# Transformer layer with sparse attention, state-space mixer and feed-forward blocks

A Trainium2 kernel in Tile, and a series of changes to it. Each change is traced through the code, then its result is given.

The kernel holds 272 token columns per half, 256 prompt and 16 sample, in eight 128-row chunks, each as a high and a low part (`XH`, `XL`), and every `gemm` sums three products of such parts in PSUM. `mix` projects the normalised input, runs compressed, selected and window attention beside a chunked state-space scan, and sums both with the residual in its output loop; `ffn` does the gated feed-forward work. A `Norm` stores chunks unnormalised, accumulates sums in `accS` and `accQ`, and applies `rstd` and `nmr` later. TensorE does the matmuls, ScalarE and VectorE read PSUM, GpSimd takes part of the SBUF arithmetic, and weights stream in by DMA. The framework derives all semaphores from tile accesses, gives a slot at the first write, and releases a tile only after all its accessors.

## The inputs

The reference program's inputs, by name, type and shape:

~~~text
x_prompt: float32 [1, 512, 1024]
x_sample: float32 [8, 4, 1024]
cache_k_cmp: float32 [1, 80, 128, 2, 64]
cache_v_cmp: float32 [1, 80, 128, 2, 64]
cache_k_slc: float32 [1, 80, 128, 2, 64]
cache_v_slc: float32 [1, 80, 128, 2, 64]
cache_k_win: float32 [1, 8, 512, 2, 64]
cache_v_win: float32 [1, 8, 512, 2, 64]
state_ssm: float32 [1, 8, 8, 64, 64]
state_conv: float32 [1, 8, 3, 768]
page_table: int32 [8, 8]
w_in: float32 [1, 1024, 2592]
b_gate: float32 [1, 24]
conv_w: float32 [1, 4, 768]
conv_b: float32 [1, 768]
dt_bias: float32 [1, 8]
a_log: float32 [1, 8]
d_skip: float32 [1, 8]
ssm_norm_w: float32 [1, 512]
cmp_k_w1: float32 [1, 32, 64, 128]
cmp_k_w2: float32 [1, 128, 64]
cmp_k_pe: float32 [1, 32, 64]
cmp_v_w1: float32 [1, 32, 64, 128]
cmp_v_w2: float32 [1, 128, 64]
cmp_v_pe: float32 [1, 32, 64]
w_out: float32 [1, 1024, 1024]
ln1_g: float32 [1, 1024]
ln1_b: float32 [1, 1024]
ln2_g: float32 [1, 1024]
ln2_b: float32 [1, 1024]
ln3_g: float32 [1, 1024]
ln3_b: float32 [1, 1024]
ffn1_w_gate: float32 [1, 1024, 2816]
ffn1_w_up: float32 [1, 1024, 2816]
ffn1_w_down: float32 [1, 2816, 1024]
ffn2_w_gate: float32 [1, 1024, 2816]
ffn2_w_up: float32 [1, 1024, 2816]
ffn2_w_down: float32 [1, 2816, 1024]
~~~

## The kernel

This version passes the check below. Parts that the changes do not touch are left out, as marked.

~~~python
import math
from contextlib import ExitStack
from itertools import chain, count
import numpy as np
import concourse.bass as bass
import concourse.tile as tile
from concourse import mybir
from concourse._compat import with_exitstack
import concourse._compat as _compat
def _warn_once_fixed(msg, *args, **kwargs):
    kwargs.pop("level", None)
_compat.warn_once_per_call_stack = _warn_once_fixed
_compat.log.warn_once_per_call_stack = _warn_once_fixed
try:
    bass.log.warn_once_per_call_stack = _warn_once_fixed
except Exception:
    pass
F32 = mybir.dt.float32
F32R = mybir.dt.float32r
BF = mybir.dt.bfloat16
I32 = mybir.dt.int32
AF = mybir.ActivationFunctionType
OP = mybir.AluOpType
AX = mybir.AxisListType
HP, HS = 256, 16
HT = HP + HS
D, KD = 1024, 8
DFF, KF = 2816, 22
ALPHA = 2.0 ** 0.25
LN_EPS = 1e-5
NEG = -1e30
NPAGE = 80
GELU_C = math.sqrt(2.0 / math.pi)
# ... lines 34 to 43 left out
    def rows(a):
        o = np.zeros((128, a.shape[1]))
        o[: a.shape[0]] = a
        return o
# ... lines 48 to 98 left out
C_OFF, C_ARR = _consts()
P_COLS = [("g1", 8), ("b1", 8), ("g2", 8), ("b2", 8), ("g3", 8), ("b3", 8), ("cw", 24), ("cb", 6),
          ("dsk", 4), ("nw", 4), ("bgate", 24), ("dtb", 8), ("alog", 8), ("pe", 32), ("w2", 128)]
P_OFF = {}
# ... lines 103 to 106 left out
P_N = _n
IN_TILES = ["kc", "vc", "ks", "kw", "vs", "vw", "q0", "q1", "q2", "q3",
# ... lines 109 to 112 left out
IN_COL = {"kc": 1800, "vc": 1928, "ks": 2056, "vs": 2184, "kw": 2312, "vw": 2440}
# ... lines 114 to 118 left out
class Weights:
    def __init__(self, nc, pool, units, dma, ahead):
        self.nc, self.pool, self.units, self.dma, self.n = nc, pool, units, dma, 0
        self.raw, self.raws = [], None
        self.ahead = ahead
    def fetch(self, ap):
        _, nk, m = ap.shape
        raw = self.raws[0].tile([128, 8, 128], F32, name="w_raw", bufs=self.raws[1])
        self.dma.dma_start(raw[:, :nk, :m], ap)
        return raw
    def load(self):
        self.raw.append(self.fetch(self.units[self.n + len(self.raw)]))
    def get(self, pool=None):
        nc, ap = self.nc, self.units[self.n]
        hi, lo = ((pool or self.pool).tile([128, 8, 128], F32R, name=n, bufs=1 if pool else 3) for n in ("w_hi", "w_lo"))
        if isinstance(ap, str):
            self.n += 1
            _, nk, m = self.ahead.units[ap].shape
            for t, src in zip((hi, lo), self.ahead.parts[ap]):
                self.dma.dma_start(t.bitcast(F32)[:, :nk, :m], src[:, :nk, :m])
            return hi, lo
        if not self.raw:
            self.load()
        raw = self.raw.pop(0)
        self.n += 1
        _, nk, m = ap.shape
        nc.scalar.activation(hi[:, :nk, :m], raw[:, :nk, :m], AF.Copy)
        nc.vector.tensor_tensor(lo[:, :nk, :m], raw[:, :nk, :m], hi.bitcast(F32)[:, :nk, :m], op=OP.subtract)
        return hi, lo
class Ahead:
    def __init__(self, nc, pool, units):
        self.nc, self.units = nc, units
        self.parts = {n: [pool.tile([128, 8, 128], F32, name=f"{p}_{n}") for p in ("high", "rest")] for n in units}
    def run(self, W, pool):
# ... lines 153 to 155 left out
        for i, n in enumerate(names):
            _, nk, m = self.units[n].shape
            hi = pool.tile([128, 8, 128], F32R, name="a_hi", bufs=2)
# ... lines 159 to 167 left out
def step_kernel(ctx, tc, I, O, stop=99):
    nc = tc.nc
    MUL, ADD, SUB, MAX = OP.mult, OP.add, OP.subtract, OP.max
    PS = bass.MemoryType.PSUM
    keep = ctx.enter_context(tc.tile_pool(name="keep", bufs=1))
    wpool = ctx.enter_context(tc.tile_pool(name="wpool", bufs=3))
    def f32(t):
        return t.bitcast(F32)
    def cst(tile_, k, eng=nc.sync, rows=128):
        a, b = C_OFF[k]
        eng.dma_start(tile_[:rows], I["cst"][:rows, a:b])
    def split(hi, lo, src):
        nc.scalar.activation(hi, src, AF.Copy)
        nc.vector.tensor_tensor(lo, src, f32(hi), op=SUB)
    def pcol(k):
        a, b = P_OFF[k]
        return par[:, a:b]
    par = keep.tile([128, P_N], F32, name="par")
    ident = keep.tile([128, 128], F32, name="ident")
    ones = keep.tile([128, 128], F32, name="ones")
    eps1 = keep.tile([128, 1], F32, name="eps1")
    eps4 = keep.tile([128, 1], F32, name="eps4")
    XH, XL = [None] * KD, [None] * KD
    def new_x(d):
        XH[d] = keep.tile([128, 2, HT + 2], F32R, name=f"XH{d}", tag=f"XH{d}")
        XL[d] = keep.tile([128, 2, HT + 2], F32R, name=f"XL{d}", tag=f"XL{d}")
    units = []
    def ffn_units(n):
        for f in range(KF):
            units.extend([I["wg" + n][f], I["wu" + n][f]])
        for d in range(KD):
            units.extend([I["wd" + n][d][:, k0:min(k0 + 8, KF)] for k0 in (0, 8, 16)])
# ... lines 200 to 202 left out
    def unit(name, ap):
        named[name] = ap
        units.append(name)
# ... lines 206 to 223 left out
    ahead = Ahead(nc, ctx.enter_context(tc.tile_pool(name="rests", bufs=1, space=bass.MemoryType.DRAM)), named)
    W = Weights(nc, wpool, units, nc.sync, ahead)
    raw1 = ExitStack()
    W.raws = raw1.enter_context(tc.tile_pool(name="raw1", bufs=1)), 4
    with tc.tile_pool(name="xload", bufs=1) as xp:
# ... lines 229 to 233 left out
        for h in range(2):
            for a in range(2):
                xr = xp.tile([128, 4, HT], F32, name=f"xr{h}{a}")
# ... lines 237 to 245 left out
    def gemm(ps, wt, rhs, nk, k0=0, start=True, stop=True, m=128):
        hi, lo = wt
        rh, rl = rhs
        for k in range(nk):
            b = start and k == 0
            e = stop and k == nk - 1
            nc.tensor.matmul(ps, hi[:, k, :m], rh(k0 + k), start=b, stop=False)
            nc.tensor.matmul(ps, hi[:, k, :m], rl(k0 + k), start=False, stop=False)
            nc.tensor.matmul(ps, lo[:, k, :m], rh(k0 + k), start=False, stop=e)
    def xcols(h, wide):
        n = HT + 2 if (wide and h == 0) else HT
        return (lambda k: XH[k][:, h, :n]), (lambda k: XL[k][:, h, :n]), n
    def padd(out, a, b):
        nc.gpsimd.tensor_tensor(out, a, b, op=ADD)
    def pmul(out, a, b):
        nc.gpsimd.tensor_tensor(out, a, b, op=MUL)
    class Norm:
        def __init__(self, pool, g, b, n, eps, to_x=True, sums=nc.gpsimd):
# ... lines 264 to 266 left out
            self.m0 = pool.tile([128, 2, HT], F32, name="ln_m0")
            self.accS = keep.tile([128, 2, HT], F32, name=f"accS{n}", tag="accS")
            self.accQ = keep.tile([128, 2, HT], F32, name=f"accQ{n}", tag="accQ")
            self.y, self.rest = [], []
            self.extra_done = False
            if to_x:
                a = P_OFF[f"g{n}"][0]
                gb = par[:, a:a + 2 * KD].rearrange("p (i d) -> p i d", i=2)
                self.gb = [pool.tile([128, 2, KD], F32R, name=f"ln_gb{i}") for i in range(2)]
                split(*self.gb, gb)
        def mean0(self, s, bank):
            for h in range(2):
                pm = bank(0)
                nc.tensor.matmul(pm[:, :HT], ones, s[:, h], start=True, stop=True)
                nc.scalar.activation(self.m0[:, h], pm[:, :HT], AF.Copy, scale=1.0 / 128)
        def tile(self, d, s, pool, h=slice(0, 2), src=None):
            last = d == KD - 1
            q = pool.tile([128, 2, HT], F32, name="ln_q", bufs=2)
            if h.start == 0:
                if self.to_x:
                    new_x(d)
                else:
                    self.y.append(keep.tile([128, 2, HT], F32, name=f"y{d}", tag=f"XH{d}"))
            eng = nc.vector if last else self.sums
            if src is None:
                nc.vector.tensor_tensor(s[:, h], s[:, h], self.m0[:, h], op=SUB)
            else:
                for i in range(h.start, h.stop):
                    nc.vector.tensor_tensor(s[:, i], src[i], self.m0[:, i], op=SUB)
            nc.scalar.activation(q[:, h], s[:, h], AF.Square)
            if self.to_x:
                nc.scalar.activation(XH[d][:, h, :HT], s[:, h], AF.Identity, scale=self.g[:, d:d + 1])
                nc.vector.scalar_tensor_tensor(XL[d][:, h, :HT], s[:, h], self.g[:, d:d + 1],
                                               f32(XH[d])[:, h, :HT], op0=MUL, op1=SUB)
            else:
                nc.vector.tensor_scalar(self.y[d][:, h], s[:, h], self.g[:, d:d + 1], None, op0=MUL)
            for acc, v in ((self.accS, s), (self.accQ, q)):
                if last and not self.to_x:
                    self.rest.append(v[:, h.start])
                elif d == 0:
                    nc.vector.tensor_copy(acc[:, h], v[:, h])
                else:
                    eng.tensor_tensor(acc[:, h], v[:, h], acc[:, h], op=ADD)
            if self.to_x and h.start == 0:
                for t, part in zip((XH[d], XL[d]), self.gb):
                    nc.scalar.activation(t[:, 0, HT:], part[:, :, d], AF.Copy)
        def stats(self, pool, bank, halves=(0, 1)):
            if 0 in halves:
                self.rstd = keep.tile([128, 2, HT], F32, name=f"rstd{self.n}", tag="rstd")
                self.nmr = keep.tile([128, 2, HT], F32, name=f"nmr{self.n}", tag="nmr")
            for h in halves:
# ... lines 318 to 323 left out
                mq = pool.tile([128, 2, HT], F32, name="ln_mq", bufs=1)
                nc.scalar.activation(mq[:, 1], pm, AF.Square, scale=1.0 / D)
                nc.scalar.activation(mq[:, 0], pm, AF.Copy, scale=1.0 / D)
                v = pool.tile([128, 2, HT], F32, name="ln_v", bufs=1)
# ... lines 328 to 337 left out
        def fold(self, ps, h, cw, out, pool):
            m = cw.shape[0]
            if h == 0:
                nc.vector.tensor_copy(cw, ps[:m, HT:HT + 2])
            t = pool.tile([128, HT], F32, name="fold_t", bufs=2)
            nc.vector.tensor_tensor(t[:m], ps[:m, :HT], self.rstd[:m, h], op=MUL)
            nc.vector.scalar_tensor_tensor(out, self.nmr[:m, h], cw[:, 0:1], t[:m], op0=MUL, op1=ADD)
        def value(self, d, out, pool):
            u = pool.tile([128, 2, HT], F32, name="val_u", bufs=2)
            nc.scalar.activation(u, self.nmr, AF.Identity, scale=self.g[:, d:d + 1], bias=self.b[:, d:d + 1])
            padd(out, f32(XH[d])[:, :, :HT], f32(XL[d])[:, :, :HT])
            pmul(out, out, self.rstd)
            padd(out, out, u)
    def ffn(pre, post, last, pp):
        turn = count()
        def mm_bank():
            tag, bufs = (("sc", 3), ("mm", 2), ("mm", 2), ("sc", 3), ("sc", 3), ("tp", 2), ("tp", 2))[next(turn) % 7]
            return pp.tile([128, 512], F32, name="mm", tag=tag, bufs=bufs)
        def st_bank(i):
            return mm_bank() if i else pp.tile([128, 512], F32, name="ln_ps", tag="pv", bufs=1)
        with tc.tile_pool(name="ffn", bufs=1) as fp:
            hH = fp.tile([128, KF, 2, HT], F32R, name="hH")
            hL = fp.tile([128, KF, 2, HT], F32R, name="hL")
# ... lines 361 to 365 left out
            with tc.tile_pool(name="ffn_g", bufs=1) as gp:
                for f in range(KF):
# ... lines 368 to 370 left out
                    for which in range(2):
                        wt = W.get()
                        cw = gp.tile([128, 2], F32, name="cw", bufs=4)
                        for h in range(2):
# ... lines 375 to 381 left out
                            else:
                                src = gp.tile([128, HT], F32, name="fold_o", bufs=2)
                                pre.fold(ps, h, cw, src, gp)
                            if which == 0:
                                sg[h] = gp.tile([128, HT], F32, name="sg", bufs=3)
# ... lines 387 to 390 left out
                            else:
                                hf = gp.tile([128, HT], F32, name="hf", bufs=2)
# ... lines 393 to 397 left out
            with tc.tile_pool(name="ffn_d", bufs=1) as dp:
                nrm = Norm(dp, *post, eps4, to_x=not last)
                tab = dp.tile([128, 1], F32, name="tab")
                nc.scalar.activation(tab, f32(hH)[:, KF - 1, 1, 0:1], AF.Sqrt, scale=0.0, bias=eps1)
                for d in range(KD):
                    for _ in range(3 if d == 0 else 2):
                        next(side, None)
                    t = dp.tile([128, 2, HT], F32, name="res", bufs=2)
# ... lines 406 to 411 left out
                    def down(i, h):
                        gemm(ps[h][:, :HT], wts[i], (lambda k: hH[:, k, h], lambda k: hL[:, k, h]),
                             min(8, KF - 8 * i), 8 * i, start=i == 0, stop=i == 2)
                    def residual(h):
                        nc.vector.scalar_tensor_tensor(t[:, h], t[:, h], 2.0 * ALPHA, ps[h][:, :HT],
                                                       op0=MUL, op1=ADD)
                    if d < KD - 1:
# ... lines 419 to 425 left out
                        nrm.tile(d, t, dp)
                    else:
                        for h in range(2):
# ... lines 429 to 431 left out
                            nrm.tile(d, t, dp, slice(h, h + 1))
                            if last:
                                nrm.stats(dp, st_bank, (h,))
                                for e in range(KD):
                                    u = dp.tile([128, HT], F32, name="fin_u", bufs=6)
# ... lines 437 to 443 left out
    ptab = keep.tile([1, 64], I32, name="ptab")
    nc.gpsimd.dma_start(ptab, bass.AP(tensor=I["ptab"].tensor, offset=I["ptab"].offset, ap=[[64, 1], [1, 64]]))
    pp_all = ctx.enter_context(tc.tile_pool(name="psum", bufs=1, space=PS))
# ... lines 447 to 450 left out
    def rope_swap(dst, src):
        for q in range(4):
            o, i = slice(q * 32, q * 32 + 32), slice((q ^ 1) * 32, (q ^ 1) * 32 + 32)
            if q % 2:
                nc.scalar.activation(dst[o], src[i], AF.Copy)
            else:
                nc.vector.tensor_copy(dst[o], src[i])
    def gelu2(x, pool, n):
        p = x.shape[0]
        a = pool.tile([128, n], F32, name="ge_a", bufs=1)
        nc.scalar.activation(a[:p], x, AF.Square)
        nc.vector.tensor_scalar(a[:p], a[:p], 0.044715, 1.0, op0=MUL, op1=ADD)
        nc.vector.tensor_tensor(a[:p], a[:p], x, op=MUL)
        nc.scalar.activation(a[:p], a[:p], AF.Tanh, scale=GELU_C)
        nc.vector.scalar_tensor_tensor(a[:p], a[:p], 1.0, x, op0=ADD, op1=MUL)
        return a
    def mix(n1):
        class S:
            pass
        def pool(es, name, **kw):
            return es.enter_context(tc.tile_pool(name=name, bufs=1, **kw))
        with ExitStack() as es:
            pp = pp_all
            mp = pool(es, "mix")
            S.G = mp.tile([128, 5, 24], F32, name="G")
            S.dt = mp.tile([128, 5, 8], F32, name="dt")
            S.dta = mp.tile([128, 5, 8], F32, name="dta")
            S.qbd = mp.tile([128, 2, 4, 32], F32, name="qbd")
            S.newk = mp.tile([128, 2, 2, HS], F32, name="newk")
            S.vcat = mp.tile([128, 2, 2, HS], F32, name="vcat")
            S.peb = mp.tile([128, 2], F32, name="peb")
            S.zero = mp.tile([128, 1], F32, name="zero")
            n1.sd = keep.tile([128, 2, HT], F32, name="sd")
            S.add, S.gb = mp.tile([128, 2, HT], F32R, name="add"), mp.tile([128, 2, 128], F32R, name="gb")
            S.idr = mp.tile([128, 128], F32R, name="idr")
            nc.scalar.activation(S.idr, ident, AF.Copy)
            S.kcT = mp.tile([128, 8, 64], F32, name="kcT")
            S.vcS = mp.tile([128, 4, 128], F32, name="vcS")
            S.triu = mp.tile([128, 128], F32, name="triu")
# ... lines 490 to 493 left out
            S.QS = pool(es, "mix_o").tile([128, 8, 2, HT], F32R, name="QS")
            S.oH, S.oL = (S.QS.rearrange("p (k i) h c -> p i k h c", i=2)[:, i] for i in range(2))
            S.vrow = mp.tile([128, 8], I32, name="vrow")
            vrf = mp.tile([128, 9], F32, name="vrf")
# ... lines 498 to 502 left out
            with ExitStack() as ea:
                ap = pool(ea, "att", side="right")
                S.K = ap.tile([128, 2, 2, 2, 512], F32R, name="K")
                S.Kc = ap.tile([128, 2, 2, 32], F32R, name="Kc")
                S.V = ap.tile([128, 2, 4, 2, 64], F32, name="V")
                S.Vc = ap.tile([32, 2, 64], F32, name="Vc")
                S.mk = ap.tile([128, 4, 2, 32], BF, name="mk_c")
                S.md = ap.tile([128, 128], BF, name="mk_d")
                S.idb = ap.tile([128, 128], BF, name="idb")
                S.anyc = ap.tile([128, 4], F32, name="anyc")
# ... lines 513 to 515 left out
                cst(S.anyc, "anyc")
                nc.vector.tensor_copy(S.idb, ident)
                with ExitStack() as e:
                    ec, S.more = ExitStack(), None
                    steps = {"k": compress_sample(S, pool(ec, "mixk"), pp)}
                    with ExitStack() as e0:
                        kvq = proj_kvq(n1, S, pool(e0, "mixa"), pp)
                        for step in T0_ORDER:
                            next(steps.get(step, kvq))
                    if stop <= 1.2:
                        return
                    with ExitStack() as e0:
                        residual_rows(n1, S, pool(e0, "mixg"), pp)
                    steps["p"] = attend_prompt(S, pool(e, "mixb", side="right"), pp)
                    S.more = pool(ec, "mixr", side="right")
                    for step in T1_ORDER:
                        if step == "x" and "x" not in steps:
                            ec.close()
                            xp_ = pool(es, "mix_x")
                            S.xs = xp_.tile([128, 6, 512], F32, name="xs")
                            S.xq = xp_.tile([128, 6, 32], F32, name="xq")
# ... lines 537 to 541 left out
            S.z = pool(es, "mix_z").tile([128, 4, 2, HT], F32, name="z")
            with ExitStack() as e:
                gp = pool(e, "mixc")
                steps.update(c=ssd_prompt(S, gp, pp), s=ssd_sample(S, gp, pp))
                for step in T2_ORDER:
# ... lines 547 to 550 left out
                    else:
                        h = int(step[1])
                        if h == 0:
                            t = [S.pages.tile([128, 7, HT], F32R, name="m", tag="pg", bufs=3) for _ in range(3)]
# ... lines 555 to 558 left out
                        for k in range(4):
                            hi, lo = parts[h][0][k], parts[h][1][k]
                            nw = pcol("nw")[:, k:k + 1]
                            nc.scalar.activation(hi, S.z[:, k, h], AF.Identity, scale=nw)
                            nc.vector.scalar_tensor_tensor(lo, S.z[:, k, h], nw, f32(hi), op0=MUL, op1=SUB)
            if stop <= 1.5:
                return
            with ExitStack() as e:
                gp = pool(e, "mixf")
                n2 = Norm(gp, pcol("g2"), pcol("b2"), 2, eps1, sums=nc.vector)
                n2.eps_col = n1.sd
                nc.scalar.activation(n1.sd, n1.sd, AF.Square, scale=math.sqrt(LN_EPS) / ALPHA)
                acc, wts = {}, {}
                def attention(d):
                    wts[d] = W.get()
                    tag, bufs = (("mm", 2), ("tp", 2), ("sc", 3))[d % 3]
                    acc[d] = [pp.tile([128, 512], F32, name="acc", tag=tag, bufs=bufs) for h in range(2)]
                    r = slice(d % 4 * 32, d % 4 * 32 + 32)
                    for h in range(2):
                        ps = acc[d][h][:, :HT]
                        for i, x in enumerate((XH, XL)):
                            nc.tensor.matmul(ps, S.idr, x[d][:, h, :HT], start=i == 0, stop=False)
                        nc.tensor.matmul(ps, S.gb[r, d // 4], S.add[r, h], start=False, stop=False)
                        gemm(ps, [w[:, 4:] for w in wts[d]],
                             [lambda k, f=f: f[k + 4] for f in parts[h]], 4, start=False, stop=False)
                for d in range(3):
                    attention(d)
                for d in range(KD):
                    last = d == KD - 1
                    for h in range(2):
                        gemm(acc[d][h][:, :HT], wts[d], [f.__getitem__ for f in parts[h]], 4, start=False)
                        if d == 0:
                            if h == 0:
                                s0 = gp.tile([128, 2, HT], F32, name="res", bufs=2)
                            nc.scalar.activation(s0[:, h], acc[d][h][:, :HT], AF.Copy)
                            continue
                        if d == 1 and h == 1:
                            n2.mean0(s0, lambda i: pp.tile([128, 512], F32, name="ln_ps", tag="pv", bufs=1))
                            n2.tile(0, s0, gp)
                        if h == 0:
                            s = gp.tile([128, 2, HT], F32, name="res", bufs=2)
                        if h == 1 or last:
                            n2.tile(d, s, gp, slice(h, h + 1) if last else slice(0, 2), [a[:, :HT] for a in acc[d]])
                    if 1 <= d < KD - 2:
                        attention(d + 2)
        return n2
    def residual_rows(n1, S, gp, pp):
        rs = gp.tile([128, 6], F32, name="rs")
        cst(rs, "rs")
        m = gp.tile([128, 2, 4, 32], F32, name="rs_m")
        nc.vector.memset(m, 0.0)
        for i, k in enumerate(("g1", "b1")):
            nc.vector.tensor_copy(m[:, :, :, 3 * i:3 * i + 3],
                                  pcol(k).rearrange("p (j q) -> p j q", j=2)[:, :, :, None].to_broadcast([128, 2, 4, 3]))
        gb = gp.tile([128, 2, 128], F32, name="rs_gb")
        pt = pp.tile([128, 4, 128], F32, name="tp", bufs=2)
        for j in range(2):
            nc.tensor.transpose(pt[:, j], m[:, j].rearrange("p a b -> p (a b)"), ident)
        nc.vector.tensor_copy(gb, pt[:, :2])
        t = gp.tile([128, 2, HT], F32, name="rs_t")
        nc.scalar.activation(t, n1.nmr, AF.Identity, scale=rs[:, 0:1], bias=rs[:, 1:2])
        nc.vector.tensor_tensor(t, t, n1.sd, op=MUL)
        for i, (src, dst) in enumerate(((t, S.add), (gb, S.gb))):
            hi = gp.tile([128, 2, src.shape[2]], F32R, name=f"rs_hi{i}")
            nc.scalar.activation(hi, src, AF.Copy)
            nc.vector.tensor_tensor(src, src, f32(hi), op=SUB)
            a, b = (rs[:, 2 + 2 * i + j:3 + 2 * i + j] for j in range(2))
            nc.vector.tensor_scalar(src, src, b, None, op0=MUL)
            nc.vector.scalar_tensor_tensor(dst, f32(hi), a, src, op0=MUL, op1=ADD)
    def proj(n1, gp, pp, out=None, m=128, tag="sc", bufs=3):
        wt = W.get()
        if out is None:
            t = gp.tile([128, 2, HT], F32, name="pj_u", bufs=2)
            out = ((t[:m], slice(0, HT)),)
        elif len(out) == 1:
            t = out[0][0]
        else:
            t = gp.tile([128, 2, HT], F32, name="pj_t", bufs=1)
        base = gp.tile([128, 2, HT], F32, name="pj_b", bufs=1)
        cw = gp.tile([128, 2], F32, name="pj_cw", bufs=3)
        for h in range(2):
            ps = pp.tile([128, 512], F32, name="pj", tag=tag, bufs=bufs)
            rh, rl, n = xcols(h, True)
            gemm(ps[:m, :n], wt, (rh, rl), KD, m=m)
            if not n1.extra_done:
                n1.extra_done = True
                n1.stats(gp, lambda i: pp.tile([128, 512], F32, name="ln_ps", tag="tp", bufs=2))
            if h == 0:
                nc.vector.tensor_copy(cw[:m], ps[:m, HT:HT + 2])
                nc.gpsimd.tensor_scalar(base[:m], n1.nmr[:m], cw[:m, 0:1], cw[:m, 1:2], op0=MUL, op1=ADD)
            nc.vector.tensor_tensor(t[:m, h], ps[:m, :HT], n1.rstd[:m, h], op=MUL)
        for o, c in out:
            nc.vector.tensor_tensor(o, t[:m, :, c], base[:m, :, c], op=ADD)
        return t
    def proj_kvq(n1, S, gp, pp):
        cos = gp.tile([128, 2, HT], F32, name="cos")
        sin = gp.tile([128, 2, HT], F32, name="sin")
        cst(cos.rearrange("p a b -> p (a b)"), "cos")
        cst(sin.rearrange("p a b -> p (a b)"), "sin")
        cT = [gp.tile([128, 8, 66], F32, name=f"cT{i}") for i in range(2)]
        for kv in range(2):
            pe = pcol("pe")[:, kv * 16:kv * 16 + 16].rearrange("p (a s) -> p s a", a=2)
            nc.vector.tensor_copy(cT[kv][:, :, 64:66], pe)
        cmp_ = compress_prompt(S, cT, gp, pp)
        def tile_(name):
# ... lines 664 to 666 left out
            if name[0] != "v":
                v = gp.tile([128, 2, HT], F32, name="pj_f", bufs=2)
                sw = gp.tile([128, 2, HT], F32, name="pj_sw", bufs=2)
# ... lines 670 to 691 left out
            elif name in ("vs", "vw"):
                br = int(name == "vw")
                nc.vector.tensor_copy(S.vcat[:, :, br], v[:, :, HP:])
                pt = pp.tile([128, 4, 2, 64], F32, name="tp", bufs=2)
# ... lines 696 to 723 left out
    def compress_prompt(S, cT, gp, pp):
        w2 = pcol("w2")
        for kv in range(2):
            cH = gp.tile([128, 8, 66], F32R, name="cH")
            cL = gp.tile([128, 8, 66], F32R, name="cL")
            split(cH, cL, cT[kv])
            ps = pp.tile([128, 2, 128], F32, name="mm", bufs=2)
# ... lines 731 to 738 left out
            fs = gp.tile([128, 8, 66], F32, name="cp_f", tag="cL").rearrange("p a b -> p (a b)")[:66, :256]
            nc.vector.tensor_copy(fs, ps[:66].rearrange("p a b -> p (a b)"))
            px = pp.tile([128, 512], F32, name="tp", bufs=2)
# ... lines 742 to 745 left out
            x = gp.tile([128, 2, 32], F32, name="cp_x", bufs=1)
            nc.scalar.activation(x.rearrange("p g n -> p (g n)"), px[:, :64], AF.Identity, bias=S.peb[:, kv:kv + 1])
            ge = gelu2(x.rearrange("p g n -> p (g n)"), gp, 64)
            po = pp.tile([128, 512], F32, name="tp", bufs=2)
            if kv == 0:
                nc.tensor.matmul(po[0:64, :64], w2[:, 0:64], ge, start=True, stop=True)
                kc = gp.tile([128, 2, 32], F32, name="cp_kc", tag="cp_x", bufs=1).rearrange("p g n -> p (g n)")[:64]
                nc.scalar.activation(kc, po[0:64, :64], AF.Copy, scale=0.5)
                for g in range(2):
# ... lines 755 to 757 left out
                    lo_ = gp.tile([64, 32], F32R, name="cp_lo", bufs=2)
                    nc.vector.tensor_tensor(lo_, src, f32(S.Kc)[0:64, g, 0], op=SUB)
                    for dup in range(2):
                        nc.sync.dma_start(f32(S.Kc)[dup * 64:dup * 64 + 64, g, 1], f32(lo_))
            else:
                for g in range(2):
                    nc.tensor.matmul(po[0:32, g * 64:g * 64 + 64], ge[:, g * 32:g * 32 + 32], w2[:, 64:128],
                                     start=True, stop=True)
                nc.scalar.activation(S.Vc, po[0:32, 0:128].rearrange("p (g d) -> p g d", g=2), AF.Copy, scale=0.5)
            yield
    def proj_gates(n1, S, gp, pp):
        dgT = proj(n1, gp, pp, m=32)[:33]
        nc.scalar.activation(dgT[32:33], n1.sd[32:33], AF.Copy, scale=1.0 / ALPHA)
        dg = gp.tile([128, 5, 33], F32, name="dg")
        nc.gpsimd.memset(dg, 0.0)
        pt = pp.tile([128, 5, 33], F32, name="tp", bufs=2)
        for j in range(4):
            nc.tensor.transpose(pt[:, j], dgT[:, j // 2, (j % 2) * 128:(j % 2) * 128 + 128], ident[:33, :33])
        smp = gp.tile([33, 32], F32, name="dg_s")
        nc.vector.tensor_copy(smp.rearrange("p (h c) -> p h c", h=2), dgT[:, :, HP:])
        nc.tensor.transpose(pt[:32, 4], smp, ident[:33, :33])
        nc.vector.tensor_copy(dg[:, 0:4], pt[:, 0:4])
        nc.vector.tensor_copy(dg[:32, 4], pt[:32, 4])
        bg = pcol("bgate")
        e = gp.tile([128, 5, 24], F32, name="dg_e")
        nc.vector.tensor_tensor(e, dg[:, :, 8:32], bg[:, None, :].to_broadcast([128, 5, 24]), op=ADD)
        nc.scalar.activation(e, e, AF.Exp, scale=-1.0)
        nc.vector.tensor_scalar(e, e, 1.0, None, op0=ADD)
        nc.vector.reciprocal(S.G, e)
        nc.vector.tensor_tensor(S.G, S.G, dg[:, :, 32:33].to_broadcast([128, 5, 24]), op=MUL)
        x = gp.tile([128, 5, 8], F32, name="sp_x")
        a = gp.tile([128, 5, 8], F32, name="sp_a")
        b = gp.tile([128, 5, 8], F32, name="sp_b")
        c = gp.tile([128, 5, 8], F32, name="sp_c")
        nc.vector.tensor_tensor(x, dg[:, :, 0:8], pcol("dtb")[:, None, :].to_broadcast([128, 5, 8]), op=ADD)
        nc.vector.tensor_scalar(b, x, -1.0, None, op0=MUL)
        nc.vector.tensor_tensor(a, x, b, op=MAX)
        nc.scalar.activation(a, a, AF.Exp, scale=-1.0)
        nc.vector.tensor_scalar(b, a, 2.0, None, op0=ADD)
        nc.vector.reciprocal(b, b)
        nc.vector.tensor_tensor(a, a, b, op=MUL)
        nc.vector.tensor_tensor(b, a, a, op=MUL)
        nc.vector.tensor_scalar(c, b, 1.0 / 17, None, op0=MUL)
        for k in (15, 13, 11, 9, 7, 5, 3):
            nc.vector.tensor_scalar(c, c, 1.0 / k, None, op0=ADD)
            nc.vector.tensor_tensor(c, c, b, op=MUL)
        nc.vector.tensor_scalar(c, c, 1.0, 2.0, op0=ADD, op1=MUL)
        nc.vector.tensor_tensor(c, c, a, op=MUL)
        nc.vector.tensor_scalar(x, x, 0.0, None, op0=MAX)
        nc.vector.tensor_tensor(S.dt, x, c, op=ADD)
        al = gp.tile([128, 8], F32, name="sp_al")
        nc.scalar.activation(al, pcol("alog"), AF.Exp)
        nc.vector.tensor_scalar(al, al, -1.0, None, op0=MUL)
        nc.vector.tensor_tensor(S.dta, S.dt, al[:, None, :].to_broadcast([128, 5, 8]), op=MUL)
    def proj_x(n1, S, gp, pp):
        stc = gp.tile([128, 6, 24], F32, name="stc")
        nc.sync.dma_start(stc, I["stc"])
        half = gp.tile([128, 30], F32, name="cv_half")
        nc.vector.tensor_scalar(half[:, :24], pcol("cw"), 0.5, None, op0=MUL)
        nc.vector.tensor_scalar(half[:, 24:], pcol("cb"), 0.5, None, op0=MUL)
        for i in range(6):
            hp_ = gp.tile([128, 3 + 512], F32, name="hist_p", bufs=2)
            hs = gp.tile([128, 8, 7], F32, name="hist_s", bufs=2)
            nc.vector.memset(hp_[:, 0:3], 0.0)
            nc.vector.tensor_copy(hs[:, :, 0:3], stc[:, i].rearrange("p (b k) -> p b k", k=3))
            us = gp.tile([128, 2, HS], F32, name="hist_u", bufs=2)
# ... lines 824 to 830 left out
            e = gp.tile([128, 2, HT], F32, name="si_e", tag="pj_b", bufs=1).rearrange("p a b -> p (a b)")
# ... lines 832 to 841 left out
            e = gp.tile([128, 2, HT], F32, name="si_e", tag="pj_b", bufs=1).rearrange("p a b -> p (a b)")
# ... lines 843 to 846 left out
    def proj_z(n1, S, gp, pp, i):
        z = S.z[:, i]
        proj(n1, gp, pp, ((z, slice(0, HT)),), tag="mm", bufs=2)
        e = gp.tile([128, 2, HT], F32, name="si_e", bufs=1)
        nc.scalar.activation(e, z, AF.Tanh, scale=0.5)
        nc.vector.scalar_tensor_tensor(z, e, 1.0, z, op0=ADD, op1=MUL)
    def attend_prompt(S, gp, pp):
        def bank():
            return pp.tile([128, 512], F32, name="sc", bufs=3)
        def turn():
            return pp.tile([128, 512], F32, name="tp", bufs=2)
        def compressed(qt):
# ... lines 859 to 863 left out
            m = gp.tile([128, 8], F32, name="ac_m", bufs=2)
            p = gp.tile([128, 8, 32], F32, name="ac_p", bufs=1)
# ... lines 866 to 877 left out
        def probs(qt, h, br):
# ... lines 879 to 884 left out
            m = gp.tile([128, 2], F32, name="at_m", bufs=4)
            if br:
                p = keep.tile([128, 2, HT], F32, name="at_p", tag=("accS", "accQ")[h % 2])
                p = p.rearrange("p a b -> p (a b)")[:, :w]
            else:
                p = gp.tile([128, 512], F32, name="at_p", bufs=2)[:, :w]
# ... lines 891 to 896 left out
        for qt in range(4):
            pc = compressed(qt)
            n = qt + 1
            for hp in range(4):
                g = hp // 2
                if hp % 2 == 0:
                    pv = pp.tile([128, 4, 128], F32, name="pv", bufs=1)
# ... lines 904 to 906 left out
                tc_ = gp.tile([32, 2, 128], F32, name="tc", bufs=1)
                nc.vector.tensor_copy(tc_, pt[:32, 0:2])
                def outs(v, t, start=False, stop=False):
                    for hh in range(2):
                        nc.tensor.matmul(pv[hh * 64:hh * 64 + 64, hp % 2], v, t[:, hh], start=start, stop=stop)
                ts = []
                for br in range(2):
                    t = gp.tile([128, 4, 2, 128], F32, name="pT", bufs=3)
# ... lines 915 to 930 left out
    def ssd_prompt(S, gp, pp):
        lt = gp.tile([128, 128], F32, name="lt")
        cst(lt, "lt")
        state = gp.tile([128, 4, 64], F32, name="state")
        dsk = pcol("dsk")
        ec = None
        for c in range(4):
            xc = S.xs[:, :, c * 128:c * 128 + 128]
            td = gp.tile([128, 8, 128], F32, name="td")
# ... lines 940 to 943 left out
            pt = pp.tile([128, 512], F32, name="sc", bufs=3)
            for i in range(4):
                nc.tensor.transpose(pt[:, i * 128:i * 128 + 128], xc[:, i], ident)
            xdt = gp.tile([128, 8, 64], F32, name="xdt")
            nc.vector.tensor_tensor(xdt, pt.rearrange("p (h d) -> p h d", h=8),
                                    S.dt[:, c][:, :, None].to_broadcast([128, 8, 64]), op=MUL)
            pt = pp.tile([128, 512], F32, name="sc", bufs=3)
            nc.tensor.transpose(pt[:, :128], xc[:, 4], ident)
            nc.tensor.matmul(pt[:, 128:136], lt, dc, start=True, stop=True)
            bt = gp.tile([128, 128], F32, name="bt")
            nc.scalar.activation(bt, pt[:, :128], AF.Copy)
            tail = gp.tile([128, 8], F32, name="tail")
            nc.scalar.activation(tail, pt[:, 128:136], AF.Exp)
            xt = gp.tile([128, 8, 64], F32, name="xt")
            pmul(xt, xdt, tail[:, :, None].to_broadcast([128, 8, 64]))
            cbm = gp.tile([128, 2, 128], F32, name="cbm")
            cb = (pt[:, 256:384], pp.tile([128, 512], F32, name="cb", tag="mm", bufs=2)[:, :128])
# ... lines 961 to 964 left out
            w = gp.tile([128, 8, 128], F32, name="wdec")
            for a in range(2):
                sg = pp.tile([128, 4, 128], F32, name="sg", tag="sc", bufs=3)
# ... lines 968 to 971 left out
            if c > 0:
                pe_ = pp.tile([128, 4, 128], F32, name="sc", bufs=3)
# ... lines 974 to 976 left out
                ec = gp.tile([128, 4, 128], F32, name="ecs", tag="e", bufs=3)
                nc.scalar.activation(ec, pe_, AF.Exp)
                cs = gp.tile([128, 4, 128], F32, name="cs", tag="e", bufs=3)
                pmul(cs, ec, xc[:, 5][:, None, :].to_broadcast([128, 4, 128]))
            y = [pp.tile([128, 2, 128], F32, name="y", tag=tag, bufs=bufs) for tag, bufs in (("pv", 1), ("sc", 3))]
            def of(h):
                return y[h // 4][(h % 2) * 64:(h % 2) * 64 + 64, (h % 4) // 2]
# ... lines 984 to 989 left out
            up = pp.tile([128, 512], F32, name="up", tag="sc", bufs=3)[:, :256].rearrange("p (a b) -> p a b", a=4)
# ... lines 991 to 1005 left out
    def ssd_sample(S, gp, pp):
        dsk = pcol("dsk")
        triS = gp.tile([32, 32], F32, name="triS")
        ltS = gp.tile([32, 32], F32, name="ltS")
        oneB = gp.tile([32, 8], F32, name="oneB")
        cumr = gp.tile([32, 256], F32, name="cumr")
        gm = gp.tile([128, 8], F32, name="gm")
        rep = gp.tile([8, 128], F32, name="rep")
        hsel = gp.tile([8, 4], F32, name="hsel")
# ... lines 1015 to 1019 left out
        pt = pp.tile([128, 512], F32, name="sc", bufs=3)
        for i in range(4):
            nc.tensor.transpose(pt[:32, i * 128:i * 128 + 128], xq[:, i], ident)
        xd = gp.tile([32, 8, 64], F32, name="xd_s", tag="xdt")
        nc.vector.tensor_tensor(xd, pt[:32].rearrange("p (h d) -> p h d", h=8),
                                ds_[:, :, None].to_broadcast([32, 8, 64]), op=MUL)
        pt = pp.tile([128, 512], F32, name="sc", bufs=3)
# ... lines 1027 to 1032 left out
        bs = gp.tile([32, 2, 64], F32, name="bs")
        nc.vector.tensor_copy(bs, pt[:32, :128].rearrange("p (g n) -> p g n", g=2))
        tl = gp.tile([32, 8], F32, name="tl_s")
        nc.scalar.activation(tl, pt[:32, 128:136], AF.Exp)
        ee = gp.tile([8, 8], F32, name="ee")
        nc.scalar.activation(ee, pt[:8, 136:144], AF.Exp)
        er = gp.tile([128, 2, 2, 4], F32, name="er")
# ... lines 1040 to 1042 left out
        sc = gp.tile([128, 2, 4], F32, name="sc_s")
        nc.vector.tensor_tensor(sc, er[:, :, 0], er[:, :, 1], op=ADD)
        xt = gp.tile([32, 8, 64], F32, name="xt_s", tag="pj_t", bufs=1)
        pmul(xt, xd, tl[:, :, None].to_broadcast([32, 8, 64]))
        tds = gp.tile([32, 8, 32], F32, name="td_s", tag="td")
        pmul(tds, triS[:, None, :].to_broadcast([32, 8, 32]), dds[:, :, None].to_broadcast([32, 8, 32]))
        sg = pp.tile([128, 4, 128], F32, name="sg", tag="sc", bufs=3)
        sgs = sg[:32].rearrange("p a b -> p (a b)")[:, 0:256]
        nc.tensor.matmul(sgs, ltS, tds, start=True, stop=True)
        cbm = gp.tile([32, 2, 32], F32, name="cbm_s")
# ... lines 1053 to 1057 left out
        ws = gp.tile([32, 8, 32], F32, name="w_s", tag="wdec")
# ... lines 1059 to 1062 left out
        y = pp.tile([128, 4, 128], F32, name="pv", bufs=1)
# ... lines 1064 to 1066 left out
        ys = gp.tile([128, 4, 32], F32, name="ys")
        pmul(ys, xq[:, 0:4], dsk[:, :, None].to_broadcast([128, 4, 32]))
        nc.vector.tensor_tensor(ys, ys, y[:, :, :32], op=ADD)
        cbd = gp.tile([128, 8, 32], F32, name="cbd")
# ... lines 1071 to 1074 left out
        for qd in range(2):
            yi = pp.tile([128, 4, 128], F32, name="pv", bufs=1)
            for b in range(4):
                if b % 2 == 0:
                    h0a = gp.tile([128, 2, 256], F32, name="h0a", bufs=3)
# ... lines 1080 to 1082 left out
            yis = gp.tile([128, 4, 64], F32, name="yis", bufs=1)
            nc.vector.tensor_tensor(yis, yi[:, 0:2].rearrange("p a (b d) -> p (a b) d", b=2),
                                    sc[:, qd][:, :, None].to_broadcast([128, 4, 64]), op=MUL)
            pt = pp.tile([128, 512], F32, name="sc", bufs=3)
# ... lines 1087 to 1094 left out
        mx = gp.tile([8, 4, 8], F32, name="mx")
        nc.vector.tensor_tensor(mx, hsel[:, :, None].to_broadcast([8, 4, 8]),
                                ee[:, None, :].to_broadcast([8, 4, 8]), op=MUL)
        pt = pp.tile([128, 512], F32, name="sc", bufs=3)
        nc.tensor.matmul(pt[:, :32], rep, mx.rearrange("p a b -> p (a b)"), start=True, stop=True)
        ex = gp.tile([128, 4, 8], F32, name="ex")
        nc.scalar.activation(ex.rearrange("p a b -> p (a b)"), pt[:, :32], AF.Copy)
        yield
        for gr in range(4):
            if gr % 2 == 0:
                bx = gp.tile([32, 8, 64], F32, name="bx")
                nc.vector.tensor_tensor(bx, oneB[:, :, None].to_broadcast([32, 8, 64]),
                                        bs[:, gr // 2][:, None, :].to_broadcast([32, 8, 64]), op=MUL)
            u_ = pp.tile([128, 4, 128], F32, name="sc", bufs=3)
            nc.tensor.matmul(u_, xt[:, gr * 2:gr * 2 + 2], bx, start=True, stop=True)
            h0b = gp.tile([128, 8, 64], F32, name="h0b", tag="e", bufs=3)
# ... lines 1111 to 1115 left out
    def ssd_norm(S, h, sd, gp, pp):
# ... lines 1117 to 1119 left out
        pm = pp.tile([128, 512], F32, name="sc", bufs=3)
        for k in (0, 2):
            sq = gp.tile([128, 2, HT], F32, name="rm_q", tag="si_e", bufs=1)
# ... lines 1123 to 1125 left out
        sm = gp.tile([128, HT], F32, name="rm_s", bufs=1)
# ... lines 1127 to 1141 left out
    def selected(S, b):
        t = S.pages.tile([128, 16, 128], F32, name="pg", bufs=3)
        for i in range(2):
            pages(t[:, i * 8:i * 8 + 8], I["kslc"], b + i)
        return t
    def window(S, k, qd):
        t = S.pages.tile([128, 4, 512], F32, name="win", tag="pg", bufs=3)
        for r in (slice(0, 2), slice(2, 4)):
            o = slice(qd * 4 + r.start, qd * 4 + r.stop)
            nc.sync.dma_start(t[:, r], I[k][:, o])
            nc.scalar.dma_start(O[k][:, o], t[:, r])
        return t
    def compress_sample(S, gp, pp):
        w2 = pcol("w2")
        units = []
        for pr in range(4):
            raw = []
            for b in range(2):
                raw.append(S.pages.tile([128, 8, 256], F32, name="pg", bufs=3))
                pages(raw[b], I["cmp"], pr * 2 + b)
            for kv in range(2):
# ... lines 1163 to 1165 left out
                cH = gp.tile([128, 16, 16, 8], F32R, name="cs_H", bufs=2)
                cL = (S.more if kv else gp).tile([128, 16, 16, 8], F32R, name="cs_L", bufs=1)
# ... lines 1168 to 1172 left out
                ps = pp.tile([128, 2, 2, 2, 64], F32, name="mm", bufs=2)
                for half in range(2):
                    def cols(t):
                        return lambda s: t[:, 2 * s:2 * s + 2].rearrange("p g i n -> p (g i n)")
                    gemm(ps[:, half].rearrange("p g b n -> p (g b n)"), wts[half], (cols(cH), cols(cL)), 8)
                x = gp.tile([128, 2, 2, 64], F32, name="cs_x", bufs=1)
# ... lines 1179 to 1181 left out
                po = pp.tile([128, 512], F32, name="tp", bufs=2)
# ... lines 1183 to 1194 left out
    def attend_sample(S, gp, pp):
        cn = {}
        for k, w, rows in (("mnew", 4, 128), ("mwin", 4, 128), ("sel", 256, 32), ("hm", 24, 128), ("bdm", 4, 128),
                           ("jidx", 16, 128), ("bo4", 128, 128)):
            cn[k] = gp.tile([rows, w], F32, name="c_" + k)
            cst(cn[k], k, rows=rows)
        def quad(qd):
            pt = pp.tile([128, 512], F32, name="sn", tag="tp", bufs=2)
            nc.tensor.matmul(pt[:, 72:96], cn["sel"][:, qd * 128:qd * 128 + 128], S.G[:32, 4], start=True, stop=True)
            gt = gp.tile([128, 24], F32, name="as_gt", bufs=2)
            nc.vector.tensor_tensor(gt, pt[:, 72:96], cn["hm"], op=MUL)
            gr = gp.tile([128, 3], F32, name="as_gr", bufs=2)
            nc.vector.tensor_reduce(gr, gt.rearrange("p (h b) -> p b h", b=3), axis=AX.X, op=ADD)
            def rows(b):
                return slice(b * 32, b * 32 + 32), S.qbd[:, qd, b], qd * 4 + b
            def scores():
                return pp.tile([128, 512], F32, name="tp", bufs=2)
# ... lines 1212 to 1217 left out
            sn = gp.tile([128, 72], F32, name="as_sn", bufs=2)
            nc.vector.tensor_copy(sn, pt[:, :72])
            p = gp.tile([128, 1028 + 516], F32, name="as_p", bufs=2)
# ... lines 1221 to 1237 left out
            m = gp.tile([128, 3], F32, name="as_m", bufs=2)
            sm = gp.tile([128, 3], F32, name="as_s", bufs=2)
            pc = gp.tile([128, 2, 64], F32, name="as_pc", bufs=2)
# ... lines 1241 to 1246 left out
            pi = pp.tile([128, 512], F32, name="pi", tag="sc", bufs=3)
            nc.tensor.matmul(pi[:, :64], cn["bo4"], pc[:, 0], start=True, stop=True)
            ic = gp.tile([128, 64], F32, name="as_ic", bufs=2)
            nc.vector.tensor_copy(ic, pi[:, :64])
            im = gp.tile([128, 16], F32, name="as_im", bufs=2)
            nc.vector.tensor_reduce(im, ic.rearrange("p (j k) -> p j k", k=4), axis=AX.X, op=ADD)
            nc.vector.tensor_tensor(im[:, 1:16], im[:, 1:16], ic[:, 3:63:4], op=ADD)
            mn = gp.tile([128, 2], F32, name="as_mn", bufs=2)
            nc.vector.tensor_reduce(mn[:, 0:1], im[:, 1:15], axis=AX.X, op=OP.min)
            cd = gp.tile([128, 16], F32, name="as_cd", bufs=2)
# ... lines 1257 to 1280 left out
            pn = gp.tile([128, 2, 4, 4], F32, name="as_pn", bufs=2)
# ... lines 1282 to 1286 left out
            for a in range(0, 12, 4):
                pt = pp.tile([128, 4, 128], F32, name="tp", bufs=2)
# ... lines 1289 to 1292 left out
            pt = pp.tile([128, 4, 128], F32, name="tp", bufs=2)
            pnT = gp.tile([32, 128], F32, name="as_pnT", bufs=1)
# ... lines 1295 to 1298 left out
            T = [p[:, c:c + 128] for c in starts] + [pc.rearrange("p a b -> p (a b)")]
            pt = pp.tile([128, 4, 128], F32, name="tp", bufs=2)
            nc.tensor.transpose(pt[:32, 0], S.vcat[:, qd].rearrange("p a b -> p (a b)"), ident)
            vn = gp.tile([32, 128], F32, name="as_vn", bufs=1)
            nc.vector.tensor_copy(vn, pt[:32, 0])
            yield
            oc = pp.tile([128, 512], F32, name="o", tag="tp", bufs=2)[:, 0:128]
            nc.tensor.matmul(oc, pnT, vn, start=True, stop=False)
            vt = []
            for b in range(4):
                if b % 2 == 0:
                    vp = S.pages.tile([128, 2, 8, 128], F32, name="vp", tag="pg", bufs=3)
# ... lines 1311 to 1317 left out
            def blocks(bs, stop):
                for b in bs:
                    r, _, bb = rows(b)
                    k = slice((bb % 2) * 64, (bb % 2) * 64 + 63)
                    nc.tensor.matmul(oc[r], T[12][k, r], S.vcS[k, bb // 2], start=False, stop=stop)
# ... lines 1323 to 1332 left out
            os_ = gp.tile([128, 128], F32, name="as_o", bufs=1)
            nc.vector.tensor_copy(os_, oc)
            pt = pp.tile([128, 4, 128], F32, name="tp", bufs=2)
            nc.tensor.transpose(pt[:, 0], os_, ident)
            o_ = gp.tile([128, 4, HS], F32, name="as_t", bufs=2)
# ... lines 1338 to 1349 left out
_KV, _N = 2, 64
def _tiles(w, m=128):
    k, n = w.shape
    return w.reshape(k // 128, 128, n // m, m).transpose(2, 1, 0, 3)
def _cols(a):
    return a.reshape(-1, 128).T
def _layout(x):
# ... lines 1357 to 1378 left out
    for n, s in (("bgate", "b_gate"), ("dtb", "dt_bias"), ("alog", "a_log")):
# ... lines 1380 to 1395 left out
_OUT = {"y": (2, 128, KD, HT), "kv": (128, 6, 2, HT), "kwin": (128, 8, 512), "vwin": (128, 8, 512),
# ... lines 1397 to 1399 left out
    def rows(a):
        a = np.moveaxis(a, (-2, -1), (0, 1))
        return a[:, :HP].reshape((512,) + a.shape[2:]), a[:, HP:].reshape((32,) + a.shape[2:])
# ... lines 1403 to 1421 left out
def kernel(**inputs):
# ... lines 1423 to 1426 left out
    I = {k: nc.dram_tensor(f"in_{k}", a.shape, mybir.dt.from_np(a.dtype), kind="ExternalInput").ap()
         for k, a in arrays.items()}
    O = {k: nc.dram_tensor(f"out_{k}", s, F32, kind="ExternalOutput").ap() for k, s in _OUT.items()}
# ... lines 1430 to 1434 left out
~~~

## The check

Each version is built for the chip and then run in the instruction-level simulator with its race detector on. The run must end, and the outputs must be finite and agree with the reference within bounds. A version can fail by a data race (a PSUM bank conflict among them), a semaphore race, a deadlock, NaN or inf, wrong values, a read of memory that it has not written, or a refusal by the build. The simulator fills memory that was never written with NaN and refuses most reads of bytes that still belong to an earlier tile. Tile gives a tile its slot at its first write; tiles of one tag take their slots in the order in which the code first writes them, while other ready work may be reordered; a deadlock over slots is found when the kernel is built.

## Change 1, to the kernel above

~~~diff
--- before.py
+++ after.py
@@ -525,7 +525,7 @@
                     if stop <= 1.2:
                         return
                     with ExitStack() as e0:
-                        residual_rows(n1, S, pool(e0, "mixg"), pp)
+                        residual_rows(n1, S, pool(e0, "mixg"))
                     steps["p"] = attend_prompt(S, pool(e, "mixb", side="right"), pp)
                     S.more = pool(ec, "mixr", side="right")
                     for step in T1_ORDER:
@@ -602,19 +602,11 @@
                     if 1 <= d < KD - 2:
                         attention(d + 2)
         return n2
-    def residual_rows(n1, S, gp, pp):
+    def residual_rows(n1, S, gp):
         rs = gp.tile([128, 6], F32, name="rs")
         cst(rs, "rs")
-        m = gp.tile([128, 2, 4, 32], F32, name="rs_m")
-        nc.vector.memset(m, 0.0)
-        for i, k in enumerate(("g1", "b1")):
-            nc.vector.tensor_copy(m[:, :, :, 3 * i:3 * i + 3],
-                                  pcol(k).rearrange("p (j q) -> p j q", j=2)[:, :, :, None].to_broadcast([128, 2, 4, 3]))
         gb = gp.tile([128, 2, 128], F32, name="rs_gb")
-        pt = pp.tile([128, 4, 128], F32, name="tp", bufs=2)
-        for j in range(2):
-            nc.tensor.transpose(pt[:, j], m[:, j].rearrange("p a b -> p (a b)"), ident)
-        nc.vector.tensor_copy(gb, pt[:, :2])
+        nc.sync.dma_start(gb, I["gb"])
         t = gp.tile([128, 2, HT], F32, name="rs_t")
         nc.scalar.activation(t, n1.nmr, AF.Identity, scale=rs[:, 0:1], bias=rs[:, 1:2])
         nc.vector.tensor_tensor(t, t, n1.sd, op=MUL)
@@ -1376,6 +1368,10 @@
                w2=np.concatenate([x["cmp_k_w2"][0], x["cmp_v_w2"][0]], 1))
     for n in "123":
         par["g" + n], par["b" + n] = _cols(x[f"ln{n}_g"][0]), _cols(x[f"ln{n}_b"][0])
+    gb = np.zeros((4, 32, 2, 128), np.float32)
+    for i, n in enumerate("gb"):
+        gb[:, 3 * i:3 * i + 3] = x[f"ln1_{n}"][0].reshape(2, 4, 128).transpose(1, 0, 2)[:, None]
+    o["gb"] = gb.reshape(128, 2, 128)
     for n, s in (("bgate", "b_gate"), ("dtb", "dt_bias"), ("alog", "a_log")):
         par[n] = np.broadcast_to(x[s][0][None, :], (128, x[s].shape[1]))
     o["par"] = np.concatenate([par[k] for k, _ in P_COLS], 1)
~~~

`residual_rows` now loads its `gb` tile by DMA from a host-built array `I["gb"]`, replacing the memset, broadcast copies and PE transposes, and no longer takes `pp`. Two things are to be checked: whether each row and column of `o["gb"]` holds the value that the transpose of `m` gave, and whether the DMA into `gb` completes before the split into `S.gb` reads and overwrites it.

In the version it starts from, `m[p, j, a, 3*i + q]` holds column `4*j + a` of `g1` (i = 0) or `b1` (i = 1) for q from 0 to 2, and columns 6 to 31 of each block stay zero. Transposed, row `32*a + 3*i + q` of `gb[:, j]` holds element `(4*j + a)*128 + p`, because `_cols` is `a.reshape(-1, 128).T`. The host views each vector as (j, a, p), transposes it to (a, j, p) and stores it at `gb[:, 3 * i:3 * i + 3]` of a zero (4, 32, 2, 128) array. `gb.reshape(128, 2, 128)` gives the same rows, so every element agrees.

`nc.sync.dma_start(gb, I["gb"])` fills the whole [128, 2, 128] tile. `nc.scalar.activation(hi, src, AF.Copy)` reads that tile next, so a wait on the DMA's semaphore is generated. The Trainium skill's page "DMA: Bandwidth & Descriptors" states that the full count of 16 means all data has landed. The subtraction that overwrites `src` reads `hi`, which orders it behind the copy. No remaining line of `residual_rows` uses `pp`.

Verdict: it passes the check.

Result: the version passed the check.

## Change 2, on top of change 1

~~~diff
--- before.py
+++ after.py
@@ -641,7 +641,7 @@
             nc.vector.tensor_tensor(t[:m, h], ps[:m, :HT], n1.rstd[:m, h], op=MUL)
         for o, c in out:
             nc.vector.tensor_tensor(o, t[:m, :, c], base[:m, :, c], op=ADD)
-        return t
+        return out[0][0]
     def proj_kvq(n1, S, gp, pp):
         cos = gp.tile([128, 2, HT], F32, name="cos")
         sin = gp.tile([128, 2, HT], F32, name="sin")
@@ -758,16 +758,15 @@
                 nc.scalar.activation(S.Vc, po[0:32, 0:128].rearrange("p (g d) -> p g d", g=2), AF.Copy, scale=0.5)
             yield
     def proj_gates(n1, S, gp, pp):
-        dgT = proj(n1, gp, pp, m=32)[:33]
-        nc.scalar.activation(dgT[32:33], n1.sd[32:33], AF.Copy, scale=1.0 / ALPHA)
-        dg = gp.tile([128, 5, 33], F32, name="dg")
+        dgT = proj(n1, gp, pp, m=32)
+        dg = gp.tile([128, 5, 32], F32, name="dg")
         nc.gpsimd.memset(dg, 0.0)
-        pt = pp.tile([128, 5, 33], F32, name="tp", bufs=2)
+        pt = pp.tile([128, 5, 32], F32, name="tp", bufs=2)
         for j in range(4):
-            nc.tensor.transpose(pt[:, j], dgT[:, j // 2, (j % 2) * 128:(j % 2) * 128 + 128], ident[:33, :33])
-        smp = gp.tile([33, 32], F32, name="dg_s")
+            nc.tensor.transpose(pt[:, j], dgT[:, j // 2, (j % 2) * 128:(j % 2) * 128 + 128], ident[:32, :32])
+        smp = gp.tile([32, 32], F32, name="dg_s")
         nc.vector.tensor_copy(smp.rearrange("p (h c) -> p h c", h=2), dgT[:, :, HP:])
-        nc.tensor.transpose(pt[:32, 4], smp, ident[:33, :33])
+        nc.tensor.transpose(pt[:32, 4], smp, ident[:32, :32])
         nc.vector.tensor_copy(dg[:, 0:4], pt[:, 0:4])
         nc.vector.tensor_copy(dg[:32, 4], pt[:32, 4])
         bg = pcol("bgate")
@@ -776,7 +775,6 @@
         nc.scalar.activation(e, e, AF.Exp, scale=-1.0)
         nc.vector.tensor_scalar(e, e, 1.0, None, op0=ADD)
         nc.vector.reciprocal(S.G, e)
-        nc.vector.tensor_tensor(S.G, S.G, dg[:, :, 32:33].to_broadcast([128, 5, 24]), op=MUL)
         x = gp.tile([128, 5, 8], F32, name="sp_x")
         a = gp.tile([128, 5, 8], F32, name="sp_a")
         b = gp.tile([128, 5, 8], F32, name="sp_b")
~~~

The change drops the 33rd row carrying `n1.sd` from `proj_gates`, removes the multiplication of `S.G` by it, and makes `proj` return `out[0][0]`. Two things are to be checked: whether every caller using the return value of `proj` receives the tile and rows it reads, and whether the attention rows weighted by `S.G` enter `acc` at the same scale as `XH`, `XL` and `S.add`.

`proj` with `out` as None sets `out = ((t[:m], slice(0, HT)),)`, so `out[0][0]` is `t[:m]`. `proj_gates` passes `m=32` and then reads 32 rows: `ident[:32, :32]`, `smp` of [32, 32] and `pt` of [128, 5, 32] all match. `proj_z` ignores the return value. The printed callers receive what they read.

In `attention`, `S.idr` adds `XH` and `XL` without `rstd`. `value` shows that the normalised input is that sum times `rstd`, plus `g * nmr + b`. `residual_rows` multiplies `t` by `n1.sd` before it becomes `S.add`, so the residual stands in `acc` as `n1.sd` times the normalised input. The epsilon is scaled to fit: `n2.eps_col` is the square of `n1.sd * math.sqrt(LN_EPS) / ALPHA`.

The common factor is therefore `n1.sd / ALPHA` per token, and the removed row 32 carried exactly that into `S.G`. Now `S.G` is a bare sigmoid. The attention rows enter `acc` too large or too small by `ALPHA / n1.sd`, token by token, and no later norm can undo a wrong ratio between summands. The layer output is wrong for prompt and sample columns.

Verdict: it gives wrong values.

Result: the version gave wrong values.

~~~text
output 0 (1, 512, 1024): relative error 2.588e-02 (under 2e-2 is asked for); farthest at (0, 0, 674): 1.4516934156417847 for 1.93588125705719
output 1 (8, 4, 1024): relative error 1.790e-01 (under 2e-2 is asked for); farthest at (2, 0, 717): 2.015338182449341 for -0.34320300817489624
output 2 (1, 1, 512, 2, 64): relative error 8.749e-07 (under 2e-2 is asked for); farthest at (0, 0, 167, 0, 6): 2.402378797531128 for 2.4023900032043457
output 3 (1, 8, 4, 2, 64): relative error 9.952e-07 (under 2e-2 is asked for); farthest at (0, 2, 3, 1, 35): -2.919678211212158 for -2.919684648513794
output 4 (1, 1, 512, 2, 64): relative error 8.803e-07 (under 2e-2 is asked for); farthest at (0, 0, 167, 1, 30): 2.702742338180542 for 2.702754259109497
[cut]
~~~

## Change 3, on top of change 1

This one passes the check and is taken as given; a later change starts from it.

~~~diff
--- before.py
+++ after.py
@@ -566,8 +566,8 @@
             with ExitStack() as e:
                 gp = pool(e, "mixf")
                 n2 = Norm(gp, pcol("g2"), pcol("b2"), 2, eps1, sums=nc.vector)
-                n2.eps_col = n1.sd
-                nc.scalar.activation(n1.sd, n1.sd, AF.Square, scale=math.sqrt(LN_EPS) / ALPHA)
+                n2.eps_col = gp.tile([128, 2, HT], F32, name="eps_col")
+                nc.scalar.activation(n2.eps_col, n1.sd, AF.Square, scale=math.sqrt(LN_EPS) / ALPHA)
                 acc, wts = {}, {}
                 def attention(d):
                     wts[d] = W.get()
~~~

## Change 4, on top of change 1

~~~diff
--- before.py
+++ after.py
@@ -588,8 +588,7 @@
                     for h in range(2):
                         gemm(acc[d][h][:, :HT], wts[d], [f.__getitem__ for f in parts[h]], 4, start=False)
                         if d == 0:
-                            if h == 0:
-                                s0 = gp.tile([128, 2, HT], F32, name="res", bufs=2)
+                            s0 = gp.tile([128, 2, HT], F32, name="res", bufs=2)
                             nc.scalar.activation(s0[:, h], acc[d][h][:, :HT], AF.Copy)
                             continue
                         if d == 1 and h == 1:
~~~

The change removes the `h == 0` guard, so `gp.tile` for `s0` is called in each half when `d` is 0. Two things are to be checked: whether the two `res` slots suffice for the `s0` and `s` tiles in their order of first write, and whether the `s0` that `mean0` and `n2.tile` read has both halves written.

Tag `res` has `bufs=2`. With d = 0 the loop now makes two tiles: the first is written in half 0 only, the second in half 1 only, each by its own `nc.scalar.activation(s0[:, h], ...)`. The first tile has no other accessor, so its slot is released after that copy, and the `s` of d = 1, first written in `n2.tile(1, ...)`, takes it. The `s` of d = 2 takes the second slot once `n2.tile(0, s0, gp)` is done. Two slots suffice.

After d = 0 the name `s0` means the second tile, whose `s0[:, 0]` no line has written. At d = 1, h = 1, `n2.mean0(s0, ...)` starts with h = 0 and gives `s[:, h]` to `nc.tensor.matmul(pm[:, :HT], ones, s[:, h], ...)`. Those 272 columns lie where pool `mixc` of `ssd_prompt` and `ssd_sample` stood until it was closed just before `mixf` opened.

The matmul reads a `res` tile's bytes that still belong to an earlier tile, and the simulator refuses it. On a chip, half 0 of `m0` and of chunk 0 would be built from leftovers.

Verdict: it reads memory that it has not written, or goes out of bounds.

Result: the version read memory that it had not written, or went out of bounds.

~~~text
RuntimeError: Attempt to read data for sbuf tensor res_9992 (id: 1034) accessed memory that's potentially conflicting with
  - td_9601 (line 930, id: 993)
~~~

## Change 5, on top of change 3

~~~diff
--- before.py
+++ after.py
@@ -588,8 +588,7 @@
                     for h in range(2):
                         gemm(acc[d][h][:, :HT], wts[d], [f.__getitem__ for f in parts[h]], 4, start=False)
                         if d == 0:
-                            if h == 0:
-                                s0 = gp.tile([128, 2, HT], F32, name="res", bufs=2)
+                            s0 = gp.tile([128, 2, HT], F32, name="res", bufs=2)
                             nc.scalar.activation(s0[:, h], acc[d][h][:, :HT], AF.Copy)
                             continue
                         if d == 1 and h == 1:
~~~

The change removes the `h == 0` guard around the allocation of `s0`, so each half calls `gp.tile`, with `n2.eps_col` still a tile of the `mixf` pool. Two things are to be checked: whether `n2.eps_col` still owns its bytes at every read by `n2.stats`, and whether both halves of the `s0` passed to `mean0` and `n2.tile` are written.

`nc.scalar.activation(n2.eps_col, n1.sd, AF.Square, ...)` fills the whole of `eps_col` before the loop. A tile's release waits for all its accessors, so no other tile is given these bytes before `n2.stats` has read them. `n2.stats` works on the sums in `accS` and `accQ`, which are complete only after the tile of d = 7, so its reads lie behind everything that d = 1 does. This place does not decide.

For d = 0 each half now calls `gp.tile`. The copy for h = 0 goes into the first `res` tile, the copy for h = 1 into the second, and `s0` is left naming the second. Nothing has written `s0[:, 0]`.

At d = 1, h = 1, `mean0` loops over both halves, and its first matmul takes `s[:, 0]` as the moving operand. `mixf` was opened when `mixc`, with the tiles of `ssd_prompt` and `ssd_sample`, had just closed, so these bytes still belong to tiles from there. The simulator refuses this read of the `res` tile; a chip would take a mean over stale numbers.

Verdict: it reads memory that it has not written, or goes out of bounds.

Result: the version read memory that it had not written, or went out of bounds.

~~~text
RuntimeError: Attempt to read data for sbuf tensor res_9993 (id: 1035) accessed memory that's potentially conflicting with
  - xdt_9615 (line 938, id: 994)
  - bt_9620 (line 944, id: 995)
~~~
